# A change to a kernel

A Trainium2 kernel in Tile for eight cores. Each change is traced through the code before it is run; then its result is given, and at the end why.

## The inputs

From the reference program:

~~~python
D_MODEL = 1024
BATCH = 1
SEQ = 2048
DEPTH = 1
D_MIX = 2 * D_MODEL
GROUP_W = D_MIX // 4
HEAD_DIM = 64
N_HEADS_DIFF = GROUP_W // (2 * HEAD_DIM)
DIFF_V_DIM = 2 * HEAD_DIM
N_HEADS_SB = GROUP_W // HEAD_DIM
N_HEADS_FOX = GROUP_W // HEAD_DIM
N_HEADS_MEM = 4
MEM_HEAD_DIM = GROUP_W // N_HEADS_MEM
MEM_LEN = 256
NUM_BUCKETS = 32
MAX_DISTANCE = 128
BLOCK_Q = 128
EPS = 1e-6
NEG = -1e30
COL_SIZES = (GROUP_W, GROUP_W, GROUP_W, GROUP_W, GROUP_W, GROUP_W, GROUP_W, GROUP_W, GROUP_W, N_HEADS_FOX, GROUP_W, D_MIX)
D_IN_PROJ = sum(COL_SIZES)
COL_SPLITS = tuple(int(c) for c in np.cumsum(COL_SIZES)[:-1])
kernel_name = 'hybrid_diff_stickbreak_fox_mem_block'
_drawn_inputs = setup_float32
def setup_float32(seed: int = 0) -> dict:
    key = jax.random.key(0)
    ks = jax.random.split(key, 12)
    f32 = jnp.float32
    x = jax.random.normal(ks[0], (BATCH, SEQ, D_MODEL), f32)
    mem = jax.random.normal(ks[1], (BATCH, MEM_LEN, D_MODEL), f32)
    w_in = jax.random.normal(ks[2], (DEPTH, D_MODEL, D_IN_PROJ), f32) * D_MODEL ** -0.5
    b_forget = jax.random.uniform(ks[3], (DEPTH, N_HEADS_FOX), f32, minval=1.0, maxval=4.0)
    w_mem_kv = jax.random.normal(ks[4], (DEPTH, D_MODEL, 2 * GROUP_W), f32) * D_MODEL ** -0.5
    w_out = jax.random.normal(ks[5], (DEPTH, D_MIX, D_MODEL), f32) * D_MIX ** -0.5
    pre_norm = 1.0 + 0.05 * jax.random.normal(ks[6], (DEPTH, D_MODEL), f32)
    post_norm = 1.0 + 0.05 * jax.random.normal(ks[7], (DEPTH, D_MODEL), f32)
    mem_norm = 1.0 + 0.05 * jax.random.normal(ks[8], (DEPTH, D_MODEL), f32)
    diff_lambda = 0.1 * jax.random.normal(ks[9], (DEPTH, 4, HEAD_DIM), f32)
    diff_head_norm = 1.0 + 0.05 * jax.random.normal(ks[10], (DEPTH, DIFF_V_DIM), f32)
    rel_bias = 0.5 * jax.random.normal(ks[11], (NUM_BUCKETS, N_HEADS_DIFF), f32)
    return {'x': x, 'mem': mem, 'w_in': w_in, 'b_forget': b_forget, 'w_mem_kv': w_mem_kv,
            'w_out': w_out, 'pre_norm': pre_norm, 'post_norm': post_norm, 'mem_norm': mem_norm,
            'diff_lambda': diff_lambda, 'diff_head_norm': diff_head_norm, 'rel_bias': rel_bias}
def setup_float32(seed=0):
    import zlib
    import numpy as np
    out = dict(_drawn_inputs(seed))
    spreads = {}
    factors = {'mem_norm': 8.0, 'diff_lambda': 4.915, 'b_forget': 2.778, 'diff_head_norm': 8.0}
    for name, (base, spread) in spreads.items():
        noise = np.random.default_rng([zlib.crc32(name.encode()), seed]).standard_normal(out[name].shape)
        drawn = base * np.exp(spread * noise) if base else spread * noise
        out[name] = __import__('jax').numpy.asarray(drawn.astype(out[name].dtype))
    for name, factor in factors.items():
        out[name] = (out[name] * factor).astype(out[name].dtype)
    return out
def setup_inputs():
    return {k: jnp.asarray(v).astype(jnp.bfloat16) for k, v in setup_float32(0).items()}
~~~

## The kernel

This version passes the check below.

~~~python
import math
import ml_dtypes
import numpy as np
import concourse.bass as bass
import concourse.tile as tile
from concourse import mybir
BF = mybir.dt.bfloat16
F32 = mybir.dt.float32
AF = mybir.ActivationFunctionType
OP = mybir.AluOpType
AX = mybir.AxisListType
ET = mybir.EngineType
GROUP = [list(range(8))]
NCH = 4
EPS = 1e-6
def input_shard_spec():
    return {"rel_bias": (None, ("core_a", "core_b"))}
def _bucket_table():
    n = np.arange(256)
    nf = np.maximum(n, 1).astype(np.float32)
    large = 16 + (np.log(nf / np.float32(16)) / np.float32(math.log(8.0)) * np.float32(16)).astype(np.int32)
    large = np.minimum(large, 31)
    bk = np.where(n < 16, n, large)
    oh = np.zeros((32, 384), np.float32)
    for d in range(256):
        oh[bk[d], d + 127] += 1.0
        oh[31, d + 127] -= 1.0
    return oh
def _consts():
    l = np.arange(128)[:, None]
    j = np.arange(128)[None, :]
    ident = (l == j).astype(np.float32)
    tri8 = np.where(l >= j, -8.0, 0.0).astype(np.float32)
    one8 = np.full((128, 128), -8.0, np.float32)
    strict = (j > l).astype(np.float32)
    causal = (j >= l).astype(np.float32)
    cumu = (l <= j).astype(np.float32)
    ones = np.ones((128, 128), np.float32)
    pairm = (l % 64 == j % 64).astype(np.float32)
    return (np.concatenate([ident, tri8, one8, strict, causal, ident[::-1], pairm], axis=1).astype(ml_dtypes.bfloat16),
            np.concatenate([cumu, ones], axis=1))
def kernel(tc, ins, outs):
    nc = tc.nc
    from contextlib import ExitStack
    with ExitStack() as st:
        _body(tc, nc, ins, outs, st)
def _body(tc, nc, ins, outs, st):
    x = ins["x"][0]
    mem = ins["mem"][0]
    w_in = ins["w_in"][0].rearrange("(k p) n -> p k n", p=128)
    w_kv = ins["w_mem_kv"][0].rearrange("(k p) n -> p k n", p=128)
    w_out = ins["w_out"][0]
    out = outs[0][0]
    pid = nc.partition_id()
    head = pid // 2
    par = pid % 2
    pool = st.enter_context(tc.sbuf_pool(name="const", bufs=1))
    work = st.enter_context(tc.sbuf_pool(name="work", bufs=1))
    gp = st.enter_context(tc.psum_pool(name="gp", bufs=3))
    sp_ = st.enter_context(tc.psum_pool(name="spp", bufs=2))
    ap_ = st.enter_context(tc.psum_pool(name="app", bufs=1))
    nc.scalar.preload_act_table_set("natural_log_exp_and_others")
    xr = [pool.tile([128, 1024], BF, name=f"xr{j}", tag="xr", bufs=2) for j in range(2)]
    for j in range(2):
        for u in range(2):
            nc.sync.dma_start(out=xr[j][u * 64:(u + 1) * 64, :], in_=x[bass.ds(pid * 64 + (2 * j + u) * 512, 64), :])
    cb_np, cst_np = _consts()
    cb_d = nc.inline_tensor(cb_np, name="cstb")
    cst_d = nc.inline_tensor(cst_np, name="cst")
    oh_d = nc.inline_tensor(_bucket_table().astype(ml_dtypes.bfloat16), name="ohb")
    cb = pool.tile([128, 896], BF, name="cb")
    nc.scalar.dma_start(out=cb[:, 0:128], in_=cb_d[:, 0:128])
    gb = pool.tile([16, 128], BF, name="gb")
    nc.scalar.dma_start(out=gb[0:8, :], in_=ins["pre_norm"][0].rearrange("(k p) -> k p", p=128))
    nc.scalar.dma_start(out=gb[8:16, :], in_=ins["mem_norm"][0].rearrange("(k p) -> k p", p=128))
    relb = pool.tile([32, 1], BF, name="relb")
    nc.scalar.dma_start(out=relb[:], in_=ins["rel_bias"][:, :])
    oh = pool.tile([32, 384], BF, name="oh")
    nc.scalar.dma_start(out=oh[:], in_=oh_d[:, :])
    nc.scalar.dma_start(out=cb[:, 128:896], in_=cb_d[:, 128:896])
    cst = pool.tile([128, 256], F32, name="cst")
    ident = cb[:, 0:128]
    tri8 = cb[:, 128:256]
    one8 = cb[:, 256:384]
    strict = cb[:, 384:512]
    causal = cb[:, 512:640]
    flip = cb[:, 640:768]
    pair = cb[:, 768:896]
    cumu = cst[:, 0:128]
    ones32 = cst[:, 128:256]
    g32 = pool.tile([128, 16], F32, name="g32")
    wk = pool.tile([128, 8, 128], BF, name="wk")
    wq = pool.tile([128, 8, 128], BF, name="wq")
    wf = pool.tile([128, 8, 128], BF, name="wf")
    wv = pool.tile([128, 8, 449], BF, name="wv")
    wm = pool.tile([128, 8, 256], BF, name="wm")
    wkv = pool.tile([128, 8, 256], BF, name="wkv")
    memx = pool.tile([128, 1024], BF, name="memx", tag="xr", bufs=2)
    c64 = lambda base: w_in[:, :, bass.ds(pid * 64 + base, 64)]
    c128 = lambda base: w_in[:, :, bass.ds(head * 128 + base, 128)]
    ld = nc.sync.dma_start
    ld(out=wk[:, :, 0:64], in_=c64(512))
    ld(out=wk[:, :, 64:128], in_=c64(2048))
    ld(out=wq[:, :, 0:64], in_=c64(0))
    ld(out=wq[:, :, 64:128], in_=c64(1536))
    ld(out=wf[:, :, 0:64], in_=c64(3072))
    ld(out=wf[:, :, 64:128], in_=c64(3584))
    ld(out=wv[:, :, 0:128], in_=c128(1024))
    ld(out=wv[:, :, 128:192], in_=c64(2560))
    ld(out=wv[:, :, 192:256], in_=c64(4096))
    with nc.allow_non_contiguous_dma(reason="one logit column"):
        ld(out=wv[:, :, 256:257], in_=w_in[:, :, bass.ds(pid + 4608, 1)])
    ld(out=wv[:, :, 257:321], in_=c64(5128))
    ld(out=wv[:, :, 321:385], in_=c64(5128 + 512))
    ld(out=wv[:, :, 385:449], in_=c64(5128 + 1024))
    bfb = pool.tile([128, 1], BF, name="bfb")
    ld(out=bfb[:], in_=ins["b_forget"][0:1, bass.ds(pid, 1)].partition_broadcast(128))
    ld(out=cst[:], in_=cst_d[:, :])
    dlb = pool.tile([128, 256], BF, name="dlb")
    dhn = pool.tile([128, 1], BF, name="dhn")
    pnb = pool.tile([128, 512], BF, name="pnb")
    wo = pool.tile([128, 16, 1024], BF, name="wo")
    xo = [pool.tile([128, 512], BF, name=f"xo{c}", tag="xo", bufs=2) for c in range(NCH)]
    bf32 = pool.tile([128, 1], F32, name="bf32")
    base = pool.tile([128, 17], F32, name="base")
    nc.vector.memset(base[:, 0:1], 0.0)
    zer = pool.tile([128, 16], F32, name="zer")
    nc.vector.memset(zer[:], 0.0)
    epsc = pool.tile([128, 1], F32, name="epsc")
    nc.vector.memset(epsc[:], EPS)
    xf = pool.tile([128, 16], F32, name="xf")
    ccol = pool.tile([128, 16], F32, name="ccol")
    V = pool.tile([128, 16, 450], BF, name="V")
    nc.gpsimd.memset(V[:, :, 0:1], 1.0)
    G = pool.tile([128, 16, 192], BF, name="G")
    send = [pool.tile([128, 8, 224], BF, name=f"send{s}", tag="send", bufs=3) for s in range(NCH)]
    recv = [pool.tile([128, 8, 224], BF, name=f"recv{s}", tag="recv", bufs=3) for s in range(NCH)]
    mine = [pool.tile([128, 512], BF, name=f"mine{s}", tag="mine", bufs=2) for s in range(NCH)]
    hTs = [pool.tile([128, 8, 128], BF, name=f"hTs{j}") for j in range(2)]
    mTs = pool.tile([128, 8, 32], BF, name="mTs")
    mT = pool.tile([128, 8, 256], BF, name="mT")
    hT = [pool.tile([128, 8, 512], BF, name=f"hT{c}", tag="hT", bufs=4) for c in range(NCH)]
    qA = [pool.tile([128, 512], BF, name=f"qA{c}") for c in range(NCH)]
    kA = [pool.tile([128, 512], BF, name=f"kA{c}") for c in range(NCH)]
    fA = [pool.tile([128, 512], BF, name=f"fA{c}") for c in range(NCH)]
    fB = [pool.tile([128, 512], BF, name=f"fB{c}") for c in range(NCH)]
    E = pool.tile([128, 256], BF, name="E")
    tz = nc.dram_tensor("tzscratch", [1, 384], BF)
    with tc.manual_schedule(engines={ET.PE, ET.Activation, ET.DVE}):
        neglam = pool.tile([128, 1], F32, name="neglam")
        dhn32 = pool.tile([128, 1], F32, name="dhn32")
        kmT = pool.tile([128, 256], BF, name="kmT")
        vm = pool.tile([128, 2, 128], BF, name="vm")
        def rsq(t):
            nc.scalar.activation(t, t, AF.Ln)
            nc.scalar.activation(t, t, AF.Exp, scale=-0.5)
        def norm_rows(src, dst, n):
            ss = work.tile([128, 1], F32, name="ss", bufs=3)
            jk = work.tile([128, 1024], BF, name="jk", bufs=1)
            nc.scalar.activation(jk[0:n, :], src, AF.Square, accum_out=ss[0:n, :])
            nc.vector.tensor_scalar(ss[0:n, :], ss[0:n, :], 1.0 / 1024, EPS, op0=OP.mult, op1=OP.add)
            rsq(ss[0:n, :])
            nc.vector.tensor_scalar(dst, src, ss[0:n, 0:1], None, op0=OP.mult)
        def hprep(j):
            h = work.tile([128, 1024], BF, name="h", bufs=2)
            norm_rows(xr[j][:], h[:], 128)
            ps = gp.tile([128, 8, 128], BF, name="g")
            for k in range(8):
                nc.tensor.transpose(ps[:, k, :], h[:, k * 128:(k + 1) * 128], ident)
            for u in range(2):
                us = slice(u * 64, (u + 1) * 64)
                nc.vector.tensor_tensor(hTs[j][:, :, us], ps[:, :, us], g32[:, 0:8].unsqueeze(2).to_broadcast([128, 8, 64]), op=OP.mult)
        def memprep():
            h = work.tile([128, 1024], BF, name="h", bufs=2)
            norm_rows(memx[0:32, :], h[0:32, :], 32)
            ps = gp.tile([128, 8, 32], BF, name="g")
            for k in range(8):
                nc.tensor.transpose(ps[:, k, :], h[0:32, k * 128:(k + 1) * 128], ident[0:32, 0:32])
            nc.vector.tensor_tensor(mTs[:], ps[:], g32[:, 8:16].unsqueeze(2).to_broadcast([128, 8, 32]), op=OP.mult)
        def share(items):
            outs_ = [o for o, i in items]
            with tc.collective(replica_groups=GROUP, shared_outs=outs_, sems=len(items)) as cc:
                incs = [cc.remote_dma_broadcast_einops(o, i, remote_sem=cc.sems[n], repeat="R p k f -> S p k R f") for n, (o, i) in enumerate(items)]
                for n, (o, i) in enumerate(items):
                    cc.wait_inc(cc.sems[n], incs[n], acquire=[o])
        def share_h(j):
            share([(hT[2 * j + u][:].rearrange("p k (r f) -> p k r f", r=8), hTs[j][:, :, u * 64:(u + 1) * 64]) for u in range(2)])
        def prep_misc():
            ps = gp.tile([128, 512], F32, name="g")
            nc.tensor.matmul(ps[0:1, 0:384], relb[:], oh[:], start=True, stop=True)
            erb = work.tile([1, 384], BF, name="erb")
            nc.scalar.activation(erb[:], ps[0:1, 0:384], AF.Exp)
            nc.vector.memset(erb[:, 0:127], 0.0)
            nc.scalar.dma_start(out=tz[:, :], in_=erb[:])
            et = work.tile([128, 256], BF, name="et")
            nc.scalar.dma_start(out=et[:], in_=bass.AP(tz[:, :].tensor, 0, [[1, 128], [1, 256]]))
            return et
        def prep_E(et):
            ps = gp.tile([128, 512], F32, name="g")
            nc.tensor.matmul(ps[:, 0:256], flip, et[:], start=True, stop=True)
            nc.vector.tensor_copy(E[:], ps[:, 0:256])
        def prep_lam():
            l32 = work.tile([128, 2, 64], F32, name="l32")
            dv = dlb[:].rearrange("p (a b d) -> p a b d", a=2, b=2)
            nc.vector.tensor_tensor(l32[:], dv[:, :, 0, :], dv[:, :, 1, :], op=OP.mult)
            ls = work.tile([128, 2], F32, name="ls")
            nc.vector.tensor_reduce(ls[:], l32[:], axis=AX.X, op=OP.add)
            le = work.tile([128, 2], F32, name="le")
            nc.scalar.activation(le[:], ls[:], AF.Exp)
            nc.vector.tensor_tensor(neglam[:], le[:, 1:2], le[:, 0:1], op=OP.subtract)
            nc.vector.tensor_scalar(neglam[:], neglam[:], -0.2, None, op0=OP.add)
            nc.vector.tensor_scalar(dhn32[:], dhn[:], 0.8, None, op0=OP.mult)
        def proj_qk(c, w, dst):
            ps = gp.tile([128, 512], F32, name="g")
            for k in range(8):
                nc.tensor.matmul(ps[:], w[:, k, :], hT[c][:, k, :], start=(k == 0), stop=(k == 7))
            nc.vector.tensor_copy(dst[:], ps[:])
        def proj_f(c):
            proj_qk(c, wf, fA[c])
            nc.sync.dma_start(out=fB[c][0:64, :], in_=fA[c][64:128, :])
            nc.sync.dma_start(out=fB[c][64:128, :], in_=fA[c][0:64, :])
        def proj_v(c, t):
            b = 4 * c + t
            ps = gp.tile([128, 512], F32, name="g")
            for k in range(8):
                nc.tensor.matmul(ps[:, 0:449], hT[c][:, k, t * 128:(t + 1) * 128], wv[:, k, :], start=(k == 0), stop=(k == 7))
            nc.vector.tensor_copy(V[:, b, 1:450], ps[:, 0:449])
            nc.vector.tensor_scalar(xf[:, b:b + 1], ps[:, 256:257], bf32[:, 0:1], None, op0=OP.add)
            nc.vector.memset(V[:, b, 257:258], 1.0)
        def sigm(dst, src, n):
            e = work.tile([128, 384], F32, name="sge")
            ev = e[:, 0:n]
            if len(src.shape) == 3:
                ev = ev.rearrange("p (a b) -> p a b", a=src.shape[1])
            nc.scalar.activation(ev, src, AF.Exp, scale=-1.0)
            nc.scalar.activation(ev, ev, AF.Ln, bias=1.0)
            nc.scalar.activation(dst, ev, AF.Exp, scale=-1.0)
        def gates(c):
            bs = slice(4 * c, 4 * c + 4)
            gv = V[:, bs, 258:450]
            nc.vector.tensor_scalar(gv, gv, -43.0, None, op0=OP.max)
            sg = work.tile([128, 4, 192], BF, name="sgo")
            for u in range(2):
                sigm(sg[:, 2 * u:2 * u + 2, :], gv[:, 2 * u:2 * u + 2, :], 384)
            nc.vector.tensor_tensor(G[:, bs, :], gv, sg[:], op=OP.mult)
            gg = work.tile([128, 4, 2, 64], BF, name="gg")
            for u in range(2):
                nc.vector.tensor_copy(gg[:, :, u, :], G[:, bs, 0:64])
            ps = gp.tile([128, 4, 128], BF, name="g")
            for t in range(4):
                nc.tensor.transpose(ps[:, t, :], gg[:, t, :, :].rearrange("p u f -> p (u f)"), ident)
            nc.vector.tensor_copy(send[c][:, :, 128:192], ps[:].rearrange("p t (r q) -> p (t r) q", r=2))
        def forget(c):
            s = slice(4 * c, 4 * c + 4)
            ab = work.tile([128, 4], F32, name="ab")
            nc.vector.scalar_tensor_tensor(ab[:], xf[:, s], -1.0, xf[:, s], op0=OP.mult, op1=OP.min)
            lf = work.tile([128, 4], F32, name="lf")
            nc.scalar.activation(ab[:], ab[:], AF.Exp)
            nc.scalar.activation(ab[:], ab[:], AF.Ln, bias=1.0)
            nc.vector.tensor_scalar(lf[:], xf[:, s], 0.0, None, op0=OP.min)
            nc.vector.tensor_tensor(lf[:], lf[:], ab[:], op=OP.subtract)
            ps = gp.tile([128, 512], F32, name="g")
            nc.tensor.matmul(ps[:, 0:4], cumu, lf[:], start=True, stop=True)
            nc.tensor.matmul(ps[:, 4:8], ones32, lf[:], start=True, stop=True)
            nc.vector.tensor_tensor_scan(base[:, 4 * c + 1:4 * c + 5], ps[:, 4:8], zer[:, 0:4], base[:, 4 * c:4 * c + 1], op0=OP.add, op1=OP.add)
            nc.vector.tensor_tensor(ccol[:, s], ps[:, 0:4], base[:, s], op=OP.add)
        def mem_kv():
            ps = gp.tile([128, 512], F32, name="g")
            for k in range(8):
                nc.tensor.matmul(ps[:, 0:256], wkv[:, k, 0:128], mT[:, k, :], start=(k == 0), stop=(k == 7))
            nc.vector.tensor_copy(kmT[:], ps[:, 0:256])
            ps = gp.tile([128, 512], F32, name="g")
            for t in range(2):
                for k in range(8):
                    nc.tensor.matmul(ps[:, t * 128:(t + 1) * 128], mT[:, k, t * 128:(t + 1) * 128], wkv[:, k, 128:256], start=(k == 0), stop=(k == 7))
            nc.vector.tensor_copy(vm[:].rearrange("p a b -> p (a b)"), ps[:, 0:256])
        msc = 128.0 ** -0.5
        def mem_items(c):
            st_ = {}
            def hv(k):
                return hT[c][:, k, :].rearrange("p (r a q) -> p r a q", a=2, q=32)[:, :, bass.ds(par, 1), :].rearrange("p r a q -> p r (a q)")
            def qproj():
                ps = gp.tile([128, 512], F32, name="g")
                for k in range(8):
                    nc.tensor.matmul(ps[:, 0:256], wm[:, k, 0:128], hv(k), start=(k == 0), stop=(k == 7))
                mq = work.tile([128, 256], BF, name="mq")
                nc.vector.tensor_copy(mq[:], ps[:, 0:256])
                st_["mq"] = mq
            def gproj():
                ps = gp.tile([128, 512], F32, name="g")
                for k in range(8):
                    nc.tensor.matmul(ps[:, 0:256], wm[:, k, 128:256], hv(k), start=(k == 0), stop=(k == 7))
                mgt = work.tile([128, 256], BF, name="mgt")
                nc.vector.tensor_scalar(mgt[:], ps[:, 0:256], -43.0, None, op0=OP.max)
                sg = work.tile([128, 256], BF, name="msg")
                sigm(sg[:], mgt[:], 256)
                nc.vector.tensor_tensor(mgt[:], mgt[:], sg[:], op=OP.mult)
                st_["g"] = mgt
            def score():
                mq = st_["mq"]
                ps = gp.tile([128, 2, 256], F32, name="g")
                for u in range(2):
                    nc.tensor.matmul(ps[:, u, :], mq[:, u * 128:(u + 1) * 128], kmT[:], start=True, stop=True)
                mx = work.tile([128, 2], F32, name="mx")
                nc.vector.tensor_reduce(mx[:], ps[:], axis=AX.X, op=OP.max)
                nc.vector.tensor_scalar(mx[:], mx[:], -msc, None, op0=OP.mult)
                den = work.tile([128, 2], F32, name="mden")
                pe = work.tile([128, 2, 256], BF, name="mpe")
                for u in range(2):
                    nc.scalar.activation(pe[:, u, :], ps[:, u, :], AF.Exp, bias=mx[:, u:u + 1], scale=msc, accum_out=den[:, u:u + 1])
                nc.vector.reciprocal(den[:], den[:])
                for u in range(2):
                    nc.vector.tensor_scalar(pe[:, u, :], pe[:, u, :], den[:, u:u + 1], None, op0=OP.mult)
                st_["p"] = pe
            def trans():
                pn = st_["p"]
                pst = gp.tile([128, 2, 256], BF, name="g")
                for u in range(2):
                    for kb in range(2):
                        nc.tensor.transpose(pst[:, kb, u * 128:(u + 1) * 128], pn[:, u, kb * 128:(kb + 1) * 128], ident)
                pT = work.tile([128, 2, 256], BF, name="mpT")
                nc.vector.tensor_copy(pT[:], pst[:])
                st_["pT"] = pT
            def pvm():
                pT = st_["pT"]
                ps = gp.tile([128, 512], F32, name="g")
                for kb in range(2):
                    nc.tensor.matmul(ps[:, 0:256], vm[:, kb, :], pT[:, kb, :], start=(kb == 0), stop=(kb == 1))
                nc.vector.tensor_tensor(send[c][:, :, 192:224], ps[:, 0:256].rearrange("p (r q) -> p r q", r=8),
                                        st_["g"][:].rearrange("p (r q) -> p r q", r=8), op=OP.mult)
            return [qproj, gproj, score, trans, pvm]
        class Cell:
            pass
        def attn_begin(c):
            a = Cell()
            a.c = c
            a.S = work.tile([128, 512], BF, name="Ssum", bufs=2)
            nc.gpsimd.memset(a.S[:], 0.0)
            a.bias = work.tile([128, 16], F32, name="fbias", bufs=2)
            nb = 4 * c + 4
            nc.vector.tensor_scalar(a.bias[:, 0:nb], ccol[:, 0:nb], base[:, 4 * c + 2:4 * c + 3], -1.0, op0=OP.subtract, op1=OP.mult)
            a.accA = ap_.tile([128, 3, 129], F32, name="accA")
            a.accB = ap_.tile([128, 389], F32, name="accB")
            a.accC = ap_.tile([128, 4, 64], F32, name="accC")
            a.started = set()
            return a
        def scores(a, b):
            c = a.c
            i = b - 4 * c
            off = max(0, i) * 128
            kc, ko = b // 4, (b % 4) * 128
            u = Cell()
            u.a, u.b, u.i, u.off = a, b, i, off
            psD = gp.tile([128, 512], F32, name="g")
            psS = sp_.tile([128, 512], F32, name="s")
            psF = gp.tile([128, 512], F32, name="g")
            sl = slice(off, 512)
            nc.tensor.matmul(psD[:, sl], kA[kc][0:64, ko:ko + 128], qA[c][0:64, sl], start=True, stop=True)
            nc.tensor.matmul(psS[:, sl], kA[kc][64:128, ko:ko + 128], qA[c][64:128, sl], start=True, stop=True)
            if b % 2 == 0:
                nc.tensor.matmul(psF[:, sl], fB[kc][0:64, ko:ko + 128], fA[c][0:64, sl], start=True, stop=True)
            else:
                nc.tensor.matmul(psF[:, sl], fA[kc][64:128, ko:ko + 128], fB[c][64:128, sl], start=True, stop=True)
            u.psS = psS
            e1 = work.tile([128, 512], F32, name="e1", bufs=2)
            nc.scalar.activation(e1[:, sl], psS[:, sl], AF.Exp, scale=0.125)
            u.sp = work.tile([128, 512], BF, name="sp", bufs=3)
            nc.scalar.activation(u.sp[:, sl], e1[:, sl], AF.Ln, bias=1.0)
            if i >= 0:
                nc.vector.tensor_tensor(u.sp[:, off:off + 128], u.sp[:, off:off + 128], strict, op=OP.mult)
            u.pD = work.tile([128, 512], BF, name="pD", bufs=3)
            nc.scalar.activation(u.pD[:, sl], psD[:, sl], AF.Exp, scale=0.125)
            if i >= -1:
                es = 0 if i >= 0 else 128
                n = min(256 - es, 512 - off)
                nc.vector.tensor_tensor(u.pD[:, off:off + n], u.pD[:, off:off + n], E[:, es:es + n], op=OP.mult)
            u.pF = work.tile([128, 512], BF, name="pF", bufs=3)
            nc.scalar.activation(u.pF[:, sl], psF[:, sl], AF.Exp, bias=a.bias[:, b:b + 1], scale=0.125)
            if i >= 0:
                nc.vector.tensor_tensor(u.pF[:, off:off + 128], u.pF[:, off:off + 128], causal, op=OP.mult)
            return u
        def tri(u):
            a, sl = u.a, slice(u.off, 512)
            nc.tensor.matmul(u.psS[:, sl], tri8, u.sp[:, sl], start=False, stop=True, skip_group_check=True)
            lo = u.off + (128 if u.i >= 0 else 0)
            if lo < 512:
                nc.tensor.matmul(u.psS[:, lo:512], one8, a.S[:, lo:512], start=False, stop=True, skip_group_check=True)
            if u.b > 0:
                nc.vector.tensor_tensor(a.S[:, sl], a.S[:, sl], u.sp[:, sl], op=OP.add)
            u.pS = work.tile([128, 512], BF, name="pS", bufs=3)
            nc.scalar.activation(u.pS[:, sl], u.psS[:, sl], AF.Exp, scale=0.125)
            if u.i >= 0:
                nc.vector.tensor_tensor(u.pS[:, u.off:u.off + 128], u.pS[:, u.off:u.off + 128], strict, op=OP.mult)
        def acc_of(a, t):
            d = a.accA[:, t, :] if t < 3 else a.accB[:, 0:129]
            f = a.accB[:, 129 + 65 * t:194 + 65 * t]
            return d, f, a.accC[:, t, :]
        def pv(u):
            a, b = u.a, u.b
            for t in range(u.off // 128, 4):
                d, f, s = acc_of(a, t)
                ts = slice(t * 128, (t + 1) * 128)
                for key, o, p, v in ((("A" if t < 3 else "B"), d, u.pD, V[:, b, 0:129]),
                                     ("B", f, u.pF, V[:, b, 193:258]),
                                     ("C", s, u.pS, V[:, b, 129:193])):
                    nc.tensor.matmul(o, p[:, ts], v, start=(key not in a.started), stop=(b == 0), skip_group_check=True)
                    a.started.add(key)
        def attn_end(a):
            c = a.c
            rd = work.tile([128, 8], F32, name="rd", bufs=2)
            nc.vector.reciprocal(rd[:, 0:3], a.accA[:, :, 0:1])
            nc.vector.reciprocal(rd[:, 3:4], a.accB[:, 0:1])
            nc.vector.reciprocal(rd[:, 4:8], a.accB[:, 129:389].rearrange("p (t f) -> p t f", t=4)[:, :, 64:65])
            for t in range(4):
                d, f, s = acc_of(a, t)
                b = 4 * c + t
                y = work.tile([128, 256], BF, name="y", bufs=2)
                nc.scalar.activation(y[:, 0:128], d[:, 1:129], AF.Copy, scale=rd[:, t:t + 1])
                nc.vector.tensor_tensor(y[:, 128:192], s, G[:, b, 64:128], op=OP.mult)
                nc.vector.scalar_tensor_tensor(y[:, 192:256], f[:, 0:64], rd[:, 4 + t:5 + t], G[:, b, 128:192], op0=OP.mult, op1=OP.mult)
                ps = gp.tile([128, 2, 128], BF, name="g")
                for w in range(2):
                    nc.tensor.transpose(ps[:, w, :], y[:, w * 128:(w + 1) * 128], ident)
                nc.vector.tensor_copy(send[c][:, 2 * t:2 * t + 2, 0:128].rearrange("p r (w q) -> p w r q", w=2),
                                      ps[:].rearrange("p w (r q) -> p w r q", r=2))
        def exchange(s):
            with tc.collective(replica_groups=GROUP, shared_outs=[recv[s][:]], sems=1) as cc:
                (rs,) = cc.sems
                inc = cc.remote_dma_broadcast_einops(recv[s][:], send[s][:], remote_sem=rs, rearrange="R P S F -> S P R F")
                cc.wait_inc(rs, inc, acquire=[recv[s][:]])
        def outproj_items(c):
            r = recv[c]
            rv = r[:].rearrange("p (h c) f -> p h c f", c=2)
            st_ = {}
            def prep():
                o = work.tile([128, 4, 64], F32, name="o")
                nc.vector.scalar_tensor_tensor(o[:], rv[:, :, 1, 0:64], neglam[:, 0:1], rv[:, :, 0, 0:64], op0=OP.mult, op1=OP.add)
                sq = work.tile([128, 4, 64], BF, name="sq")
                nc.vector.tensor_tensor(sq[:], o[:], o[:], op=OP.mult)
                gd = work.tile([128, 4, 64], F32, name="gd")
                for u in range(2):
                    us = slice(u * 64, (u + 1) * 64)
                    nc.vector.scalar_tensor_tensor(gd[us], o[us], dhn32[us, 0:1], rv[us, :, u, 128:192], op0=OP.mult, op1=OP.mult)
                mc = work.tile([128, 4, 64], BF, name="mc")
                nc.gpsimd.tensor_copy(mc[:].rearrange("p h (c q) -> p h c q", c=2), rv[:, :, :, 192:224])
                st_["gd"], st_["mc"], st_["sq"] = gd, mc, sq
            def mm(po, lhsT, k, first=False, last=False):
                for n in range(2):
                    nc.tensor.matmul(po[n * 64:(n + 1) * 64, :], lhsT, wo[:, k, n * 512:(n + 1) * 512], start=first, stop=last, skip_group_check=True)
            def part1():
                ms = gp.tile([128, 256], F32, name="g")
                nc.tensor.matmul(ms[:], one8, st_["sq"][:].rearrange("p h q -> p (h q)"), start=True, stop=True)
                rs = work.tile([128, 256], F32, name="rsd")
                nc.scalar.activation(rs[:], ms[:], AF.Ln, bias=epsc[:, 0:1], scale=-1.0 / 1024)
                nc.scalar.activation(rs[:], rs[:], AF.Exp, scale=-0.5)
                yd = work.tile([128, 256], BF, name="yd")
                nc.vector.tensor_tensor(yd[:], st_["gd"][:].rearrange("p h q -> p (h q)"), rs[:], op=OP.mult)
                po = gp.tile([128, 512], F32, name="g")
                for i in range(8):
                    mm(po, r[:, i, 64:128], 4 + i, first=(i == 0))
                for h in range(4):
                    mm(po, st_["mc"][:, h, :], 12 + h)
                for h in range(4):
                    mm(po, yd[:, h * 64:(h + 1) * 64], h, last=(h == 3))
                ss = work.tile([128, 1], F32, name="oss")
                jk = work.tile([128, 1024], BF, name="jk", bufs=1)
                nc.scalar.activation(jk[:, 0:512], po[:], AF.Square, accum_out=ss[:])
                ssb = work.tile([128, 2], BF, name="ssb")
                nc.vector.tensor_copy(ssb[:, 0:1], ss[:])
                nc.vector.tensor_tensor(ssb[:, 1:2], ss[:], ssb[:, 0:1], op=OP.subtract)
                pt = gp.tile([128, 2], F32, name="g")
                nc.tensor.matmul(pt[:, 0:1], pair, ssb[:, 0:1], start=True, stop=False)
                nc.tensor.matmul(pt[:, 0:1], pair, ssb[:, 1:2], start=False, stop=True)
                rs2 = work.tile([128, 1], F32, name="ors")
                nc.scalar.activation(rs2[:], pt[:, 0:1], AF.Ln, bias=epsc[:, 0:1], scale=1.0 / 1024)
                nc.scalar.activation(rs2[:], rs2[:], AF.Exp, scale=-0.5)
                f = work.tile([128, 512], F32, name="e1", bufs=2)
                nc.vector.scalar_tensor_tensor(f[:], po[:], rs2[:, 0:1], pnb[:], op0=OP.mult, op1=OP.mult)
                nc.vector.tensor_tensor(mine[c][:], f[:], xo[c][:], op=OP.add)
            return [prep, part1]
        def gather(c):
            ev = pool.tile([128, 8, 512], BF, name=f"ev{c}", tag="hT", bufs=4)
            with tc.collective(replica_groups=GROUP, shared_outs=[ev[:]], sems=1) as cc:
                inc = cc.remote_dma_broadcast_einops(ev[:], mine[c][:], remote_sem=cc.sems[0], repeat="R p f -> S p R f")
                cc.wait_inc(cc.sems[0], inc, acquire=[ev[:]])
            ov = out[c * 512:(c + 1) * 512, :].rearrange("(r p) (u f) -> u p r f", p=64, u=2)
            for u in range(2):
                (nc.sync if u == 0 else nc.scalar).dma_start(out=ov[u], in_=ev[u * 64:(u + 1) * 64])
        def loads1():
            ld(out=memx[0:32, :], in_=mem[bass.ds(pid * 32, 32), :])
            ld(out=wkv[:, :, 0:128], in_=w_kv[:, :, bass.ds(head * 128, 128)])
            ld(out=wkv[:, :, 128:256], in_=w_kv[:, :, bass.ds(head * 128 + 512, 128)])
            ld(out=wm[:, :, 0:128], in_=c128(4616))
            ld(out=wm[:, :, 128:256], in_=c128(5128 + 1536))
            ld(out=dlb[:], in_=ins["diff_lambda"].rearrange("o a d -> o (a d)").partition_broadcast(128))
            with nc.allow_non_contiguous_dma(reason="norm weights by partition"):
                ld(out=dhn[:], in_=ins["diff_head_norm"][0].rearrange("(p o) -> p o", o=1))
            for u in range(2):
                ld(out=pnb[u * 64:(u + 1) * 64, :], in_=ins["post_norm"][0:1, u * 512:(u + 1) * 512].partition_broadcast(64))
        def loads2():
            ld(out=wo[:, 0:4, :], in_=w_out[0:512, :].rearrange("(k p) n -> p k n", p=128))
            ld(out=wo[0:64, 4:12, :], in_=w_out[512:1024, :].rearrange("(k p) n -> p k n", p=64))
            ld(out=wo[64:128, 4:12, :], in_=w_out[1024:1536, :].rearrange("(k p) n -> p k n", p=64))
            ld(out=wo[:, 12:16, :], in_=w_out[1536:2048, :].rearrange("(k p) n -> p k n", p=128))
            for c in range(NCH):
                for u in range(2):
                    ld(out=xo[c][u * 64:(u + 1) * 64, :], in_=x[bass.ds(pid * 64 + c * 512, 64), u * 512:(u + 1) * 512])
        def proj_items(c):
            its = [lambda: proj_qk(c, wk, kA[c]), lambda: proj_qk(c, wq, qA[c]), lambda: proj_f(c)]
            for t in range(4):
                its.append(lambda t=t: proj_v(c, t))
            its.append(lambda: forget(c))
            its.append(lambda: gates(c))
            return its
        def attn_items(c):
            box = {}
            cells = list(range(4 * c + 3, -1, -1))
            us = []
            def step(i):
                if i == 0:
                    box["a"] = attn_begin(c)
                a = box["a"]
                if i < len(cells):
                    us.append(scores(a, cells[i]))
                if 0 <= i - 1 < len(cells):
                    tri(us[i - 1])
                if 0 <= i - 2 < len(cells):
                    pv(us[i - 2])
                if i == len(cells) + 1:
                    attn_end(a)
            return [lambda i=i: step(i) for i in range(len(cells) + 2)]
        def merge(a, b):
            na, nb = len(a), len(b)
            i = j = 0
            while i < na or j < nb:
                if j >= nb or (i < na and (i + 0.5) * nb <= (j + 0.5) * na):
                    a[i]()
                    i += 1
                else:
                    b[j]()
                    j += 1
        warm = work.tile([128, 512], BF, name="warm")
        nc.vector.memset(warm[:], 0.0)
        ps = gp.tile([128, 16], BF, name="g")
        nc.tensor.transpose(ps[:], gb[:], ident[0:16, 0:16])
        nc.vector.tensor_copy(g32[:], ps[:])
        hprep(0)
        share_h(0)
        hprep(1)
        et = prep_misc()
        ps = gp.tile([128, 512], F32, name="g")
        for i in range(9):
            nc.tensor.matmul(ps[:], warm[:, 0:128], warm[:], start=True, stop=True)
        share_h(1)
        nc.vector.tensor_copy(bf32[:], bfb[:])
        p0 = proj_items(0)
        for f in p0[:3]:
            f()
        loads1()
        prep_E(et)
        for f in p0[3:]:
            f()
        merge(attn_items(0), proj_items(1) + [memprep, lambda: share([(mT[:].rearrange("p k (r f) -> p k r f", r=8), mTs[:])]), loads2])
        merge(attn_items(1), proj_items(2) + [prep_lam, mem_kv] + mem_items(0))
        exchange(0)
        merge(attn_items(2), proj_items(3) + mem_items(1))
        exchange(1)
        merge(attn_items(3), mem_items(2) + [lambda: exchange(2)] + mem_items(3) + outproj_items(0) + [lambda: gather(0)] + outproj_items(1) + [lambda: gather(1)]
              + outproj_items(2) + [lambda: gather(2)])
        exchange(3)
        for f in outproj_items(3):
            f()
        gather(3)
~~~

## The check

Each version is built for the chip and then run in the instruction-level simulator with its race detector on. The run must end, and the outputs must be finite and agree with the reference within bounds. A version can fail by a data race, a semaphore race, a deadlock, NaN or inf, wrong values, a read of memory that it has not written, or a refusal by the build. The simulator fills memory that was never written with NaN and refuses most reads of bytes that still belong to an earlier tile. Tile gives a tile its slot at its first write; tiles of one tag take their slots in the order in which the code first writes them, while other ready work may be reordered; a deadlock over slots is found when the kernel is built. The race detector takes semaphore waits and drains, with what follows from them, as order. Queue order serves between TensorE's matmuls and transposes, except in the row-tile case below; on another engine it does not order a compute instruction's write after an earlier compute instruction's read, whatever the distance. It also counts as data races, when nothing orders them, two engines on one PSUM bank and 32-partition quadrant, reads included; two matmuls from different row tiles of one tiling mode into one bank and quadrant; and two Pool instructions in which different Q7 cores both read or both write the same 16 partitions, the cores being counted from each operand's start partition. A wait on an engine's compute instruction covers its earlier compute instructions. Most reads of SBUF or PSUM bytes last written under another tensor's name are refused, padding included.

## Change 1, to the kernel above

~~~diff
--- before.py
+++ after.py
@@ -62,8 +62,7 @@
     nc.scalar.preload_act_table_set("natural_log_exp_and_others")
     xr = [pool.tile([128, 1024], BF, name=f"xr{j}", tag="xr", bufs=2) for j in range(2)]
     for j in range(2):
-        for u in range(2):
-            nc.sync.dma_start(out=xr[j][u * 64:(u + 1) * 64, :], in_=x[bass.ds(pid * 64 + (2 * j + u) * 512, 64), :])
+        nc.sync.dma_start(out=xr[j][:], in_=x[j * 1024:(j + 1) * 1024, :].rearrange("(u q) m -> u q m", u=2)[:, bass.ds(pid * 64, 64), :])
     cb_np, cst_np = _consts()
     cb_d = nc.inline_tensor(cb_np, name="cstb")
     cst_d = nc.inline_tensor(cst_np, name="cst")
@@ -105,17 +104,7 @@
     ld(out=wq[:, :, 64:128], in_=c64(1536))
     ld(out=wf[:, :, 0:64], in_=c64(3072))
     ld(out=wf[:, :, 64:128], in_=c64(3584))
-    ld(out=wv[:, :, 0:128], in_=c128(1024))
-    ld(out=wv[:, :, 128:192], in_=c64(2560))
-    ld(out=wv[:, :, 192:256], in_=c64(4096))
-    with nc.allow_non_contiguous_dma(reason="one logit column"):
-        ld(out=wv[:, :, 256:257], in_=w_in[:, :, bass.ds(pid + 4608, 1)])
-    ld(out=wv[:, :, 257:321], in_=c64(5128))
-    ld(out=wv[:, :, 321:385], in_=c64(5128 + 512))
-    ld(out=wv[:, :, 385:449], in_=c64(5128 + 1024))
     bfb = pool.tile([128, 1], BF, name="bfb")
-    ld(out=bfb[:], in_=ins["b_forget"][0:1, bass.ds(pid, 1)].partition_broadcast(128))
-    ld(out=cst[:], in_=cst_d[:, :])
     dlb = pool.tile([128, 256], BF, name="dlb")
     dhn = pool.tile([128, 1], BF, name="dhn")
     pnb = pool.tile([128, 512], BF, name="pnb")
@@ -146,7 +135,7 @@
     fB = [pool.tile([128, 512], BF, name=f"fB{c}") for c in range(NCH)]
     E = pool.tile([128, 256], BF, name="E")
     tz = nc.dram_tensor("tzscratch", [1, 384], BF)
-    with tc.manual_schedule(engines={ET.PE, ET.Activation, ET.DVE}):
+    with tc.manual_schedule(engines={ET.PE, ET.Activation, ET.DVE, ET.SP}):
         neglam = pool.tile([128, 1], F32, name="neglam")
         dhn32 = pool.tile([128, 1], F32, name="dhn32")
         kmT = pool.tile([128, 256], BF, name="kmT")
@@ -173,6 +162,9 @@
         def memprep():
             h = work.tile([128, 1024], BF, name="h", bufs=2)
             norm_rows(memx[0:32, :], h[0:32, :], 32)
+            lfs["h"] = h
+        def memprepB():
+            h = lfs["h"]
             ps = gp.tile([128, 8, 32], BF, name="g")
             for k in range(8):
                 nc.tensor.transpose(ps[:, k, :], h[0:32, k * 128:(k + 1) * 128], ident[0:32, 0:32])
@@ -191,9 +183,9 @@
             erb = work.tile([1, 384], BF, name="erb")
             nc.scalar.activation(erb[:], ps[0:1, 0:384], AF.Exp)
             nc.vector.memset(erb[:, 0:127], 0.0)
-            nc.scalar.dma_start(out=tz[:, :], in_=erb[:])
+            nc.sync.dma_start(out=tz[:, :], in_=erb[:])
             et = work.tile([128, 256], BF, name="et")
-            nc.scalar.dma_start(out=et[:], in_=bass.AP(tz[:, :].tensor, 0, [[1, 128], [1, 256]]))
+            nc.sync.dma_start(out=et[:], in_=bass.AP(tz[:, :].tensor, 0, [[1, 128], [1, 256]]))
             return et
         def prep_E(et):
             ps = gp.tile([128, 512], F32, name="g")
@@ -243,6 +235,8 @@
             for u in range(2):
                 sigm(sg[:, 2 * u:2 * u + 2, :], gv[:, 2 * u:2 * u + 2, :], 384)
             nc.vector.tensor_tensor(G[:, bs, :], gv, sg[:], op=OP.mult)
+        def gatesB(c):
+            bs = slice(4 * c, 4 * c + 4)
             gg = work.tile([128, 4, 2, 64], BF, name="gg")
             for u in range(2):
                 nc.vector.tensor_copy(gg[:, :, u, :], G[:, bs, 0:64])
@@ -250,6 +244,7 @@
             for t in range(4):
                 nc.tensor.transpose(ps[:, t, :], gg[:, t, :, :].rearrange("p u f -> p (u f)"), ident)
             nc.vector.tensor_copy(send[c][:, :, 128:192], ps[:].rearrange("p t (r q) -> p (t r) q", r=2))
+        lfs = {}
         def forget(c):
             s = slice(4 * c, 4 * c + 4)
             ab = work.tile([128, 4], F32, name="ab")
@@ -259,6 +254,10 @@
             nc.scalar.activation(ab[:], ab[:], AF.Ln, bias=1.0)
             nc.vector.tensor_scalar(lf[:], xf[:, s], 0.0, None, op0=OP.min)
             nc.vector.tensor_tensor(lf[:], lf[:], ab[:], op=OP.subtract)
+            lfs[c] = lf
+        def forgetB(c):
+            s = slice(4 * c, 4 * c + 4)
+            lf = lfs[c]
             ps = gp.tile([128, 512], F32, name="g")
             nc.tensor.matmul(ps[:, 0:4], cumu, lf[:], start=True, stop=True)
             nc.tensor.matmul(ps[:, 4:8], ones32, lf[:], start=True, stop=True)
@@ -411,18 +410,23 @@
             nc.vector.reciprocal(rd[:, 0:3], a.accA[:, :, 0:1])
             nc.vector.reciprocal(rd[:, 3:4], a.accB[:, 0:1])
             nc.vector.reciprocal(rd[:, 4:8], a.accB[:, 129:389].rearrange("p (t f) -> p t f", t=4)[:, :, 64:65])
+            ys = []
             for t in range(4):
                 d, f, s = acc_of(a, t)
                 b = 4 * c + t
-                y = work.tile([128, 256], BF, name="y", bufs=2)
+                y = work.tile([128, 256], BF, name="y", bufs=4)
                 nc.scalar.activation(y[:, 0:128], d[:, 1:129], AF.Copy, scale=rd[:, t:t + 1])
                 nc.vector.tensor_tensor(y[:, 128:192], s, G[:, b, 64:128], op=OP.mult)
                 nc.vector.scalar_tensor_tensor(y[:, 192:256], f[:, 0:64], rd[:, 4 + t:5 + t], G[:, b, 128:192], op0=OP.mult, op1=OP.mult)
-                ps = gp.tile([128, 2, 128], BF, name="g")
-                for w in range(2):
-                    nc.tensor.transpose(ps[:, w, :], y[:, w * 128:(w + 1) * 128], ident)
-                nc.vector.tensor_copy(send[c][:, 2 * t:2 * t + 2, 0:128].rearrange("p r (w q) -> p w r q", w=2),
-                                      ps[:].rearrange("p w (r q) -> p w r q", r=2))
+                ys.append(y)
+            lfs["y", c] = ys
+        def attn_endB(c, t):
+            y = lfs["y", c][t]
+            ps = gp.tile([128, 2, 128], BF, name="g")
+            for w in range(2):
+                nc.tensor.transpose(ps[:, w, :], y[:, w * 128:(w + 1) * 128], ident)
+            nc.vector.tensor_copy(send[c][:, 2 * t:2 * t + 2, 0:128].rearrange("p r (w q) -> p w r q", w=2),
+                                  ps[:].rearrange("p w (r q) -> p w r q", r=2))
         def exchange(s):
             with tc.collective(replica_groups=GROUP, shared_outs=[recv[s][:]], sems=1) as cc:
                 (rs,) = cc.sems
@@ -433,6 +437,8 @@
             rv = r[:].rearrange("p (h c) f -> p h c f", c=2)
             st_ = {}
             def prep():
+                for u in range(2):
+                    ld(out=xo[c][u * 64:(u + 1) * 64, :], in_=x[bass.ds(pid * 64 + c * 512, 64), u * 512:(u + 1) * 512])
                 o = work.tile([128, 4, 64], F32, name="o")
                 nc.vector.scalar_tensor_tensor(o[:], rv[:, :, 1, 0:64], neglam[:, 0:1], rv[:, :, 0, 0:64], op0=OP.mult, op1=OP.add)
                 sq = work.tile([128, 4, 64], BF, name="sq")
@@ -455,11 +461,16 @@
                 nc.scalar.activation(rs[:], rs[:], AF.Exp, scale=-0.5)
                 yd = work.tile([128, 256], BF, name="yd")
                 nc.vector.tensor_tensor(yd[:], st_["gd"][:].rearrange("p h q -> p (h q)"), rs[:], op=OP.mult)
+                st_["yd"] = yd
+            def part2():
                 po = gp.tile([128, 512], F32, name="g")
                 for i in range(8):
                     mm(po, r[:, i, 64:128], 4 + i, first=(i == 0))
                 for h in range(4):
                     mm(po, st_["mc"][:, h, :], 12 + h)
+                st_["po"] = po
+            def part3():
+                po, yd = st_["po"], st_["yd"]
                 for h in range(4):
                     mm(po, yd[:, h * 64:(h + 1) * 64], h, last=(h == 3))
                 ss = work.tile([128, 1], F32, name="oss")
@@ -468,6 +479,9 @@
                 ssb = work.tile([128, 2], BF, name="ssb")
                 nc.vector.tensor_copy(ssb[:, 0:1], ss[:])
                 nc.vector.tensor_tensor(ssb[:, 1:2], ss[:], ssb[:, 0:1], op=OP.subtract)
+                st_["ssb"] = ssb
+            def part4():
+                po, ssb = st_["po"], st_["ssb"]
                 pt = gp.tile([128, 2], F32, name="g")
                 nc.tensor.matmul(pt[:, 0:1], pair, ssb[:, 0:1], start=True, stop=False)
                 nc.tensor.matmul(pt[:, 0:1], pair, ssb[:, 1:2], start=False, stop=True)
@@ -477,7 +491,7 @@
                 f = work.tile([128, 512], F32, name="e1", bufs=2)
                 nc.vector.scalar_tensor_tensor(f[:], po[:], rs2[:, 0:1], pnb[:], op0=OP.mult, op1=OP.mult)
                 nc.vector.tensor_tensor(mine[c][:], f[:], xo[c][:], op=OP.add)
-            return [prep, part1]
+            return [prep, part1, part2, part3, part4]
         def gather(c):
             ev = pool.tile([128, 8, 512], BF, name=f"ev{c}", tag="hT", bufs=4)
             with tc.collective(replica_groups=GROUP, shared_outs=[ev[:]], sems=1) as cc:
@@ -485,7 +499,18 @@
                 cc.wait_inc(cc.sems[0], inc, acquire=[ev[:]])
             ov = out[c * 512:(c + 1) * 512, :].rearrange("(r p) (u f) -> u p r f", p=64, u=2)
             for u in range(2):
-                (nc.sync if u == 0 else nc.scalar).dma_start(out=ov[u], in_=ev[u * 64:(u + 1) * 64])
+                (nc.sync if u == 0 else nc.sync).dma_start(out=ov[u], in_=ev[u * 64:(u + 1) * 64])
+        def loads0():
+            ld(out=wv[:, :, 0:128], in_=c128(1024))
+            ld(out=wv[:, :, 128:192], in_=c64(2560))
+            ld(out=wv[:, :, 192:256], in_=c64(4096))
+            with nc.allow_non_contiguous_dma(reason="one logit column"):
+                ld(out=wv[:, :, 256:257], in_=w_in[:, :, bass.ds(pid + 4608, 1)])
+            ld(out=wv[:, :, 257:321], in_=c64(5128))
+            ld(out=wv[:, :, 321:385], in_=c64(5128 + 512))
+            ld(out=wv[:, :, 385:449], in_=c64(5128 + 1024))
+            ld(out=bfb[:], in_=ins["b_forget"][0:1, bass.ds(pid, 1)].partition_broadcast(128))
+            ld(out=cst[:], in_=cst_d[:, :])
         def loads1():
             ld(out=memx[0:32, :], in_=mem[bass.ds(pid * 32, 32), :])
             ld(out=wkv[:, :, 0:128], in_=w_kv[:, :, bass.ds(head * 128, 128)])
@@ -502,16 +527,14 @@
             ld(out=wo[0:64, 4:12, :], in_=w_out[512:1024, :].rearrange("(k p) n -> p k n", p=64))
             ld(out=wo[64:128, 4:12, :], in_=w_out[1024:1536, :].rearrange("(k p) n -> p k n", p=64))
             ld(out=wo[:, 12:16, :], in_=w_out[1536:2048, :].rearrange("(k p) n -> p k n", p=128))
-            for c in range(NCH):
-                for u in range(2):
-                    ld(out=xo[c][u * 64:(u + 1) * 64, :], in_=x[bass.ds(pid * 64 + c * 512, 64), u * 512:(u + 1) * 512])
         def proj_items(c):
-            its = [lambda: proj_qk(c, wk, kA[c]), lambda: proj_qk(c, wq, qA[c]), lambda: proj_f(c)]
-            for t in range(4):
-                its.append(lambda t=t: proj_v(c, t))
-            its.append(lambda: forget(c))
-            its.append(lambda: gates(c))
-            return its
+            vs = [lambda t=t: proj_v(c, t) for t in range(4)]
+            qk = [lambda: proj_qk(c, wk, kA[c]), lambda: proj_qk(c, wq, qA[c])]
+            if c == 0:
+                return qk + [lambda: proj_f(c), loads0, loads1, lambda: nc.vector.tensor_copy(bf32[:], bfb[:])] + vs + [lambda: forget(c)]
+            return vs + [lambda: forget(c), lambda: gates(c), lambda: proj_f(c), lambda: forgetB(c), qk[0], lambda: gatesB(c), qk[1]]
+        def end_items(c):
+            return [lambda t=t: attn_endB(c, t) for t in range(4)]
         def attn_items(c):
             box = {}
             cells = list(range(4 * c + 3, -1, -1))
@@ -552,21 +575,23 @@
         for i in range(9):
             nc.tensor.matmul(ps[:], warm[:, 0:128], warm[:], start=True, stop=True)
         share_h(1)
-        nc.vector.tensor_copy(bf32[:], bfb[:])
-        p0 = proj_items(0)
-        for f in p0[:3]:
+        for f in proj_items(0):
             f()
-        loads1()
         prep_E(et)
-        for f in p0[3:]:
+        forgetB(0)
+        merge(attn_items(0), [lambda: gates(0), *proj_items(1)[:4], lambda: gatesB(0), memprep, *proj_items(1)[4:], memprepB,
+                              lambda: share([(mT[:].rearrange("p k (r f) -> p k r f", r=8), mTs[:])]), loads2])
+        merge(attn_items(1), end_items(0) + proj_items(2)[:5] + [prep_lam, mem_kv] + proj_items(2)[5:] + mem_items(0))
+        exchange(0)
+        m1 = mem_items(1)
+        merge(attn_items(2), end_items(1) + proj_items(3)[:5] + m1[:3] + proj_items(3)[5:] + m1[3:])
+        exchange(1)
+        m2, m3 = mem_items(2), mem_items(3)
+        o0, o1, o2 = outproj_items(0), outproj_items(1), outproj_items(2)
+        merge(attn_items(3), end_items(2) + m2 + [lambda: exchange(2)] + [m3[0], o0[0], o0[1], o0[2], m3[1], o0[3], m3[2], o0[4], lambda: gather(0)]
+              + [o1[0], o1[1], o1[2], m3[3], o1[3], m3[4], o1[4], lambda: gather(1)] + o2 + [lambda: gather(2)])
+        for f in end_items(3):
             f()
-        merge(attn_items(0), proj_items(1) + [memprep, lambda: share([(mT[:].rearrange("p k (r f) -> p k r f", r=8), mTs[:])]), loads2])
-        merge(attn_items(1), proj_items(2) + [prep_lam, mem_kv] + mem_items(0))
-        exchange(0)
-        merge(attn_items(2), proj_items(3) + mem_items(1))
-        exchange(1)
-        merge(attn_items(3), mem_items(2) + [lambda: exchange(2)] + mem_items(3) + outproj_items(0) + [lambda: gather(0)] + outproj_items(1) + [lambda: gather(1)]
-              + outproj_items(2) + [lambda: gather(2)])
         exchange(3)
         for f in outproj_items(3):
             f()
~~~

### Trace

1. Hunks in order.
 - xr: two 64-row loads per tile become one from a `[2, 64, 1024]` view.
 - The `wv`, `bfb` and `cst` loads move into `loads0`. SP joins the manual schedule.
 - `memprep`, `gates`, `forget` and `attn_end` split; `h`, `lf` and `y` cross items through `lfs`. Tag `y` goes from 2 to 4 buffers.
 - `tz`/`et` and the second output DMA move from the scalar queue to sync.
 - `xo` loads move into `prep`. `part1` becomes four parts; `po` (PSUM tag `g`, 3 buffers) crosses items.
 - `proj_items` and the main sequence are reordered.

2. The xr load. Old row for tile j, half u, line q: `pid*64 + (2j+u)*512 + q`. New: `j*1024 + u*512 + pid*64 + q`, the same. For pid=7, j=1, u=1, q=63 that is 2047, in bounds. Can a `[2,64,1024]` source fill a `[128,1024]` tile? Both hold 131072 elements in the same order, and the tile side stays a plain 128-partition pattern, so no later SBUF dim steps a partition, the case the Trainium skill's DMA page says mis-addresses. That page picks the engine count from each side's own slowest dim (here 128 and 2, so 2 engines), which allows for differing dims. Whether the builder checks shapes is not printed; this stays a small risk.

3. Moved loads. `proj_items(0)` runs kA, qA, `proj_f`, `loads0`, `loads1`, the `bf32` copy, four `proj_v`, `forget(0)`. `wv` is first read in `proj_v(0,0)`, after `loads0`; `bfb` in the copy after it; `cst` (`cumu`, `ones32`) in `forgetB(0)`, called after the whole list. Each has its writer traced first. `memx` takes an `xr` slot; `xr[0]`'s last readers are in `hprep(0)`, long before.

4. SP in program order: can an SP wait block something its own release needs? Order: early loads, `tz` write, `et` read, fB(0) copies, `loads0`, `loads1`, fB(1), `loads2`, fB(2), fB(3), then xo and output DMAs. The `tz` write waits for `erb`, which needs only `relb` and `oh` from the scalar queue. fB(0) waits for fA(0), which needs hT[0] and `wf`; neither is behind it on SP. The output DMA of `gather(0)` waits for peers' `mine[0]`; that needs xo[0], queued earlier on every core. The xo[1] load follows it. xo[2] needs the slot of xo[0], last read in `o0[4]`; xo[3] that of xo[1], read in `o1[4]`. All point backwards: no cycle.

5. `et` reads `tz` through a hand-built pattern, now on SP. Queue order would not make the data visible, since the DMA page requires the first DMA's completion semaphore. The pattern still names `tz[:, :].tensor`, the handle that the write uses, and Tile generates waits from tile/tensor accesses whichever queue issues them. Its maximum offset is 127+255=382, below 384.

6. Split lifetimes, work tags with one buffer. `lf`: `forget(0)` then `forgetB(0)` before the first merge; in that merge `forget(1)`, `gates(1)`, `proj_f(1)`, `forgetB(1)`, with no other `lf` between. Cells 2 and 3 place `prep_lam, mem_kv` or `m1[:3]` between; none uses `lf`. `h` (2 buffers): `memprepB` follows `memprep` with no third allocation between. `lfs = {}` executes before any call.

7. `y`: `attn_end(0)` writes four tiles in the first merge's last step; `end_items(0)` reads them at the head of the second. The next four are written by `attn_end(1)`, last step of that merge. Four live, four slots.

8. Merge trip, cell 0: na=6, nb=17. First test `0.5*17 <= 0.5*6` is false, so `gates(0)` runs first and G blocks 0–3 exist before `attn_end(0)`. `forgetB(0)` supplied `ccol` and `base[:, 2:3]`. Cell 1 gets `forgetB(1)`, kA, qA and fB from the first merge; cells 2 and 3 likewise one merge earlier.

9. `send`: `gatesB(3)` takes the slot of `send[0]` during the third merge; `exchange(0)` is traced before that merge. `exchange(0)` follows `end_items(0)`, `gatesB(0)` and `mem_items(0)`, so all 224 columns are filled. `exchange(2)` follows `end_items(2)` and `m2`, `exchange(3)` follows `end_items(3)`, `gatesB(3)` and `m3`. Columns 0–127, 128–191 and 192–223 are covered each time.

10. PSUM tag `g`, 3 slots, with `po` now held from `part2` to `part4` while attention steps run. Could the third slot run out? A step writes psD and psF: po+psD+psF=3. Their readers (`u.pD`, `u.pF`) are traced inside `scores`, before the next PE allocation. `m3[1]` or `m3[2]` needs one slot and frees it in the same item. In `part4`, po+pt=2. Slots come from a free pool, so a freed psD slot is reused without waiting for po. The peak is exactly 3. Banks: gp 3, sp_ 2, ap_ 3 give 8, unchanged.

11. `po` accumulation: `first=(i == 0)` is true for both 64-partition halves; they touch disjoint quadrants, so neither clears the other. No other live tile shares the bank in the gap, so the written bits survive until `part3`, which adds with start False.

12. Space, since `y` adds 1024 B per partition. Const pool padded to 32 B: weights wk/wq/wf 6144, wv 7200, wm+wkv 8192, wo 32768; hT 32768; q/k/f tiles 16384; V 14400; G 6144; send+recv 21504; xr 4096, hTs 4096, mT 4096, xo+mine 4096; the rest 8000. Total 169888. Work pool: jk+h 6144, four 3-buffered probability tags 12288, e1 4096, Ssum 2048, y 2048, sge+sgo+gg 4096, mem tiles 3584, outproj tiles 4608, erb+et+l32+warm 2816, small ones 576. Total 42304. The sum is 212192, against about 208 KiB on the skill's SBUF page, about 212,800 bytes. It fits, with about 600 bytes left.

13. `attn_end` without transposes: ACT and DVE both read accB at t=3; Tile orders same-bank pairs of two engines. `ev` slots: hT[c]'s last readers (`mem_items(c)`) precede each `gather(c)`; `m3[1]`, the last reader of hT[3], precedes `gather(3)`.

14. Weighing: no certain fault. The riskiest new access is `po` held across attention steps, closed by psD and psF being read inside `scores`. Residual risks are the margin of about 600 bytes and the unequal DMA shapes, both build refusals. The forecast is a pass.

Verdict before the run: it passes the check (chance of passing: 77 in 100).

### Result

The version passed the check.

## Why change 1 passed

A near version deadlocked:

~~~text
concourse.bass_interp.DeadlockException: Deadlock detected!
Tile xo2_153 (needed by I-707, InstDMACopy from kernel.py::530) is waiting for a slot of tag 'xo' of pool 'const' (bufs=2); all of that tag's slots are held by xo0_151, xo1_152.
If the tiles on a line above must be live at the same time, raise bufs= for their tag or give some of them another tag.
Core 0, ins I-708, InstDMACopy from kernel.py::530 deadlocked waiting for instruction I-707, InstDMACopy from kernel.py::530 to start in instruction I-708
Core 0, ins I-709, InstDMACopy from kernel.py::530 deadlocked waiting for instruction I-707, InstDMACopy from kernel.py::530 to start in instruction I-709
[cut]
~~~

From that version to this one:

~~~diff
--- before.py
+++ after.py
@@ -438,4 +438,6 @@
             st_ = {}
             def prep():
+                for u in range(2):
+                    ld(out=xo[c][u * 64:(u + 1) * 64, :], in_=x[bass.ds(pid * 64 + c * 512, 64), u * 512:(u + 1) * 512])
                 o = work.tile([128, 4, 64], F32, name="o")
                 nc.vector.scalar_tensor_tensor(o[:], rv[:, :, 1, 0:64], neglam[:, 0:1], rv[:, :, 0, 0:64], op0=OP.mult, op1=OP.add)
@@ -526,7 +528,4 @@
             ld(out=wo[64:128, 4:12, :], in_=w_out[1024:1536, :].rearrange("(k p) n -> p k n", p=64))
             ld(out=wo[:, 12:16, :], in_=w_out[1536:2048, :].rearrange("(k p) n -> p k n", p=128))
-            for c in range(NCH):
-                for u in range(2):
-                    ld(out=xo[c][u * 64:(u + 1) * 64, :], in_=x[bass.ds(pid * 64 + c * 512, 64), u * 512:(u + 1) * 512])
         def proj_items(c):
             vs = [lambda t=t: proj_v(c, t) for t in range(4)]
~~~

The place most easily broken is tag `xo`, with `bufs=2` for four tiles, once `ET.SP` is in `manual_schedule`. The only reader of `xo[c]` is the final add into `mine[c]` in `part4`, so `xo[2]` needs `xo[0]` released by `o0[4]`, in the fourth merge.

The near version issued all eight `xo` loads in `loads2`, at the end of the first merge. Its message shows `xo2_153`, wanted by I-707, waiting while xo0 and xo1 hold both slots, and I-708 and I-709 waiting for I-707 to start. That agrees with SP keeping the code's order. Behind those loads stand the `fB[2]` copies of `proj_f(2)`. The `psF` matmuls of attention cell 2 read `fB[2]`, and PE, also in manual order, must pass them before `o0[4]`. The message is cut, so this closing half is likely, read from the code.

Here each load stands in `prep` of its own `c`: xo[2] is queued after `o0[4]`, xo[3] after `o1[4]`, so every slot wait points to earlier work. The deciding rule is from the message and code: an in-order queue must not wait for a slot freed only by work needing later entries of that queue.

The original kernel had the same loads in `loads2`; SP lay outside the manual set, so their order was not binding.

On a chip. No chip run of this version is shown, and a pass in the simulator leaves that open.

The trace in hindsight. The forecast was right. Step 4 decided it: it laid out the SP order and tied xo[2] to `o0[4]` and xo[3] to `o1[4]`, though step 14 ranked `po` as riskier.

Step 7 is false in "in the first merge's last step": attention step 5 runs at j=16 (93.5 against 99) and `loads2` follows it. "Last step of that merge" is likewise false for `attn_end(1)`: step 9 runs at j=21 (209 against 215) and `pvm` follows. Both orders are harmless.

The byte total recounts to 212192, leaving about 600. The pass settles the doubts of steps 2 and 12: the build took the `[2,64,1024]` source and the space. Step 2's builder check rested on unprinted lines.

To carry over. When an engine's DMA queue is put under manual order, list the loads of every tag with fewer buffers than tiles, and check that the read which frees each slot needs nothing queued behind the load that waits for it.
